# A change to a kernel

A Trainium2 kernel in raw Bass. Each change is traced through the code before it is run; then its result is given, and at the end why.

## The inputs

From the reference program:

~~~python
D_MODEL = 1024
BATCH = 1
SEQ = 256
DEPTH = 2
DEC_BATCH = 8
DEC_SEQ = 1
PAST_LEN = 2048
PAGE_SIZE = 128
D_CONV = D_MODEL // 2
CONV_W = 3
RET_HEADS = 4
RET_DK = 128
RET_DV = 128
D_RET = RET_HEADS * RET_DK
RET_CHUNK = 128
ROPE_BASE = 10000.0
D_FF = 3584
N_EXPERTS = 8
TOP_K = 2
D_EXPERT = 3584
D_PLE = 256
EPS = 1e-6
N_IN = 3 * D_CONV + 4 * D_RET + 2 * D_MODEL
N_DENSE = (DEPTH + 1) // 2
N_MOE = DEPTH // 2
kernel_name = "hybrid_conv_retention_moe_decoder_step"
_drawn_inputs = setup_inputs
def setup_inputs(seed: int = 0) -> dict:
    key = jax.random.key(seed)
    ks = jax.random.split(key, 32)
    f32 = jnp.float32
    nrm = lambda k, shape, scale: jax.random.normal(k, shape, f32) * scale
    gain = lambda k, shape: 1.0 + 0.02 * jax.random.normal(k, shape, f32)
    return {
        "x_prompt": nrm(ks[0], (BATCH, SEQ, D_MODEL), 1.0),
        "x_sample": nrm(ks[1], (DEC_BATCH, DEC_SEQ, D_MODEL), 1.0),
        "state_conv": nrm(ks[2], (DEPTH, DEC_BATCH, CONV_W - 1, D_CONV), 1.0),
        "state_ret": nrm(ks[3], (DEPTH, DEC_BATCH, RET_HEADS, RET_DK, RET_DV), 0.1),
        "p_prompt": nrm(ks[4], (DEPTH, BATCH, SEQ, D_PLE), 1.0),
        "p_sample": nrm(ks[5], (DEPTH, DEC_BATCH, DEC_SEQ, D_PLE), 1.0),
        "norm_mix_g": gain(ks[6], (DEPTH, D_MODEL)),
        "w_in": nrm(ks[7], (DEPTH, D_MODEL, N_IN), D_MODEL ** -0.5),
        "conv_w": nrm(ks[8], (DEPTH, CONV_W, D_CONV), CONV_W ** -0.5),
        "w_conv_out": nrm(ks[9], (DEPTH, D_CONV, D_MODEL), D_CONV ** -0.5),
        "w_ret_out": nrm(ks[10], (DEPTH, RET_HEADS * RET_DV, D_MODEL), (RET_HEADS * RET_DV) ** -0.5),
        "w_o": nrm(ks[11], (DEPTH, D_MODEL, D_MODEL), D_MODEL ** -0.5),
        "norm_ffn_g": gain(ks[12], (DEPTH, D_MODEL)),
        "w_dense_gu": nrm(ks[13], (N_DENSE, D_MODEL, 2 * D_FF), D_MODEL ** -0.5),
        "w_dense_down": nrm(ks[14], (N_DENSE, D_FF, D_MODEL), D_FF ** -0.5),
        "w_router": nrm(ks[15], (N_MOE, D_MODEL, N_EXPERTS), D_MODEL ** -0.5),
        "w_exp_gu": nrm(ks[16], (N_MOE, N_EXPERTS, D_MODEL, 2 * D_EXPERT), D_MODEL ** -0.5),
        "w_exp_down": nrm(ks[17], (N_MOE, N_EXPERTS, D_EXPERT, D_MODEL), D_EXPERT ** -0.5),
        "norm_ple_g": gain(ks[18], (DEPTH, D_MODEL)),
        "w_ple": nrm(ks[19], (DEPTH, D_PLE, D_MODEL), D_PLE ** -0.5),
        "w_ple_gate": nrm(ks[20], (DEPTH, D_MODEL, D_MODEL), D_MODEL ** -0.5),
        "norm_final_g": gain(ks[21], (D_MODEL,)),
    }
def setup_inputs(seed=0):
    import zlib
    import numpy as np
    out = dict(_drawn_inputs(seed))
    spreads = {}
    factors = {'norm_ple_g': 5.186, 'norm_final_g': 2.73}
    for name, (base, spread) in spreads.items():
        noise = np.random.default_rng([zlib.crc32(name.encode()), seed]).standard_normal(out[name].shape)
        drawn = base * np.exp(spread * noise) if base else spread * noise
        out[name] = __import__('jax').numpy.asarray(drawn.astype(out[name].dtype))
    for name, factor in factors.items():
        out[name] = (out[name] * factor).astype(out[name].dtype)
    return out
~~~

## The kernel

This version passes the check below. Parts that the changes do not touch are left out, as marked.

~~~python
import numpy as np
import concourse.bass as bass
from concourse import mybir
from contextlib import ExitStack
D = 1024
SEQ = 256
NB = 8
T = SEQ + NB
KT = D // 128
DC = 512
NH = 4
DK = 128
DR = NH * DK
DFF = 3584
# ... lines 15 to 19 left out
TT = 88
CH = 2048
RAW, CAST = 6, 3
AHEAD = 2
RING = 3
C_ID, C_ONE, C_CENT = 0, 128, 256
# ... lines 26 to 31 left out
NCONST = C_TRI + TT
GAMMA = [1.0 - 2.0 ** (-5.0 - h) for h in range(NH)]
def constants():
# ... lines 35 to 60 left out
def chunk_bases():
    b, at = [], 0
    for l in range(DEPTH):
# ... lines 64 to 69 left out
        at = s["pg"] + 4
# ... lines 71 to 77 left out
def tile_bases():
    b, at = [], 10
# ... lines 80 to 89 left out
TB = tile_bases()
NORM_OF = {("in", 0): 0, ("ffn", 0): 1, ("ple", 0): 2, ("in", 1): 3, ("ffn", 1): 4, ("ple", 1): 5}
GAIN = {0: 0, 3: 8, 1: 16, 4: 24, 2: 32, 5: 40, 6: 48}
CONVW = 56
def program(nc, A, O):
# ... lines 95 to 98 left out
    with es:
        def sb(name, shape, dt=F32):
            return es.enter_context(nc.sbuf_tensor(name, shape, dt))
        def sem(name):
            return es.enter_context(nc.semaphore(name))
        raw = sb("raw", [128, RAW, CH])
        whi = sb("whi", [128, CAST, CH], F32R)
        wlo = sb("wlo", [128, CAST, CH], F32R)
# ... lines 107 to 110 left out
        con = sb("con", [128, NCONST])
# ... lines 112 to 116 left out
        ub = sb("ub", [128, 4, 2 + SEQ])
# ... lines 118 to 127 left out
        PS = es.enter_context(nc.psum_tensor("PS", [128, 8, 512], F32))
# ... lines 129 to 141 left out
        xht = xh[:, :].rearrange("p (t c) -> p t c", c=T)
        xlt = xl[:, :].rearrange("p (t c) -> p t c", c=T)
        xtok = z[0:TT, 0:3 * D].rearrange("p (t f) -> p t f", t=3)
        ptok = scr[0:TT, 0:3 * 512].rearrange("p (t f) -> p t f", t=3)
# ... lines 146 to 159 left out
        gdiag = scr[:, 0:1024].rearrange("p (k c) -> p k c", k=KT)
# ... lines 161 to 182 left out
        raw_landed = [sem(f"raw_landed{i}") for i in range(RAW)]
        hi_done, lo_done, chunk_begun = sem("hi_done"), sem("lo_done"), sem("chunk_begun")
        in_con, in_id, in_x, in_wr = sem("in_con"), sem("in_id"), sem("in_x"), sem("in_wr")
        in_vec, in_crow, in_p, p_ready, p_lo = (sem("in_vec"), sem("in_crow"), sem("in_p"),
                                                sem("p_ready"), sem("p_lo"))
        tile_ready, tile_taken = sem("tile_ready"), sem("tile_taken")
        idr_done, pad_done = sem("idr_done"), sem("pad_done")
        p_hi = sem("p_hi")
        x_ready, xh_ready, xl_ready = sem("x_ready"), sem("xh_ready"), sem("xl_ready")
# ... lines 192 to 229 left out
            sem("out_right"), sem("out_sent"))
        sq2_ready, lgT_ready, lgT_done, count_ready = (sem("sq2_ready"), sem("lgT_ready"),
                                                       sem("lgT_done"), sem("count_ready"))
        sq_root = sb("sq_root", [128, T])
        nwt = sb("nwt", [128, T])
        epsb = sb("epsb", [128, 1])
        sgate = sb("sgate", [128, 1])
        eps_done, pprod = sem("eps_done"), sem("pprod")
        ms_ready = sem("ms_ready")
        def x_at(norm, j):
            if norm == 5:
                return moe_done, 1
            if norm in (3, 6):
# ... lines 243 to 248 stand in the diff
        block = es.enter_context(nc.Block())
        def ple_loads(sp, load, rows, l, turns):
            b = CB[l]
            for i in range(4):
                load(b["pg"] + i, rows(A["w_ple_gate"][l], 8)[:, :, 256 * i:256 * i + 256], turns)
        def moe_views():
            gu = A["w_exp_gu"].rearrange("o e (k p) n -> (o e) p k n", p=128)
            dn = A["w_exp_down"].rearrange("o e (k p) n -> (o e) p k n", p=128)
# ... lines 257 to 262 left out
        def moe_body_loads(sp, load, e, g0):
            c = CB[1]["ffn"] + 4
            up, down = moe_views()
            with sp.Fori(0, 6) as i:
# ... lines 267 to 270 left out
        def moe_boundary_loads(sp, load, done, ahead, g):
# ... lines 272 to 277 left out
        def moe_pass_loads(sp, load, ps):
            with sp.Fori(0, NE - 1) as e:
                g0 = (ps * NE + e) * MOE_TURNS
                moe_body_loads(sp, load, ds(e, 1), g0)
                moe_boundary_loads(sp, load, ds(e, 1), ds(e + 1, 1), g0 + 6)
            moe_body_loads(sp, load, slice(NE - 1, NE), (ps * NE + NE - 1) * MOE_TURNS)
# ... lines 284 to 287 left out
        def _(sp):
            def load(c, src, turns=0, width=CH):
                if not (isinstance(turns, int) and c + RAW * turns < RAW):
                    sp.wait_ge(lo_done, (turns - 1) * RAW + c + 1)
                k = src.shape[1] if len(src.shape) == 3 else 1
                dst = raw[:, c % RAW, 0:width].rearrange("p (k n) -> p k n", k=k)
                sp.dma_start(dst, src).then_inc(raw_landed[c % RAW], 16)
            sp.dma_start(con[:, 0:256], A["constants"][:, 0:256]).then_inc(in_id, 16)
            xp = A["x_prompt"].rearrange("b t f -> (b t) f")
            xs = A["x_sample"].rearrange("b t f -> (b t) f")
            sp.dma_start(xtok[:, 0:2, :], xp[0:2 * TT, :].rearrange("(i p) f -> p i f", p=TT)).then_inc(in_x, 16)
            sp.dma_start(xtok[0:SEQ - 2 * TT, 2, :], xp[2 * TT:SEQ, :]).then_inc(in_x, 16)
            sp.dma_start(xtok[SEQ - 2 * TT:TT, 2, :], xs).then_inc(in_x, 16)
            def rows(w, nk):
                return w.rearrange("(k p) n -> p k n", p=128)[:, 0:nk, :]
            for l in range(DEPTH):
                b = CB[l]
# ... lines 305 to 313 stand in the diff
                    with sp.Fori(0, 2) as it:
                        for s in range(6):
                            load(b["in"] + 2 + s, win[:, :, ds(it * 1536 + 512 + 256 * s, 256)], it)
                for i in range(2):
                    load(b["conv"] + i, rows(A["w_conv_out"][l], 4)[:, :, 512 * i:512 * i + 512])
                for i in range(8):
                    at = 3 * DC + 4 * DR + 256 * i
                    load(b["gate"] + i, win[:, :, at:at + 256])
                for i in range(2):
                    load(b["ret"] + i, rows(A["w_ret_out"][l], 4)[:, :, 512 * i:512 * i + 512])
                load(b["pw"], rows(A["w_ple"][l], 2))
                for i in range(4):
                    load(b["o"] + i, rows(A["w_o"][l], 8)[:, :, 256 * i:256 * i + 256])
                if l == 0:
                    gu = rows(A["w_dense_gu"][0], 8)
                    dn = A["w_dense_down"][0].rearrange("(k p) n -> p k n", p=128)
                    for hf in range(2):
# ... lines 331 to 333 left out
                        with sp.Fori(0, 2) as it:
                            for s in range(6):
                                at = (s % 2) * DFF + 1792 * hf + 256 * (1 + s // 2)
                                load(c0 + 2 + s, gu[:, :, ds(it * 768 + at, 256)], it)
# ... lines 338 to 340 left out
                    ple_loads(sp, load, rows, l, 0)
                else:
# ... lines 343 to 345 left out
                    moe_pass_loads(sp, load, 0)
                    sp.wait_ge(routed, 1)
                    n = sp.value_load(passes[0:1, 0:1], min_val=1, max_val=3)
                    with sp.If(n > 1):
                        with sp.Fori(1, n) as ps:
                            moe_boundary_loads(sp, load, slice(NE - 1, NE), slice(0, 1), ps * (NE * MOE_TURNS) - 1)
                            moe_pass_loads(sp, load, ps)
                    with sp.Else():
                        sp.nop()
                    for s in range(2):
                        load(b["ffn"] + 4 + s, down(slice(NE - 1, NE), s, 6), n * (NE * MOE_TURNS) - 1)
                    ple_loads(sp, load, rows, l, n * (NE * MOE_TURNS))
            for i in range(3):
                for hf, half in enumerate((out_left, out_right)):
                    cols = slice(512 * hf, 512 * hf + 512)
                    sp.wait_ge(half, i + 1)
                    if i < 2:
                        sp.dma_start(O["y_prompt"][0, TT * i:TT * i + TT, cols], xtok[:, i, cols]).then_inc(out_sent, 16)
                    else:
                        sp.dma_start(O["y_prompt"][0, 2 * TT:SEQ, cols], xtok[0:80, 2, cols]).then_inc(out_sent, 16)
                        sp.dma_start(O["y_sample"][:, 0, cols], xtok[80:88, 2, cols]).then_inc(out_sent, 16)
            sp.wait_ge(out_sent, 128)
        @block.gpsimd
        def _(pool):
# ... lines 370 to 374 left out
            def squares(norm):
                tiles = {0: 5, 5: 5, 6: 6}.get(norm, KT)
                for j in range(tiles):
                    pool.wait_ge(*x_at(norm, j))
                    if j == 0:
                        if norm not in (0, 5):
                            pool.wait_ge(stat_ready, turn_of(norm))
                        link(pool.tensor_tensor(sacc[:, :], x[:, 0, :], x[:, 0, :], ALU.mult))
                    else:
                        link(pool.tensor_tensor(sq[:, :], x[:, j, :], x[:, j, :], ALU.mult))
                        ins = pool.tensor_tensor(sacc[:, :], sacc[:, :], sq[:, :], ALU.add)
                        if j == tiles - 1:
                            ins.then_inc(sq_ready, 1)
                            pool.wait_ge(sq_ready, norm + 1)
                        else:
# ... lines 390 to 403 stand in the diff
                    pool.wait_ge(chunk_begun, CB[l]["in"] + 1)
                    pool.wait_ge(so_sent, 16 * l)
                    pool.wait_ge(cout_sent, 32 * l)
                def load_state(h):
                    r = 4 * l + h
# ... lines 409 to 411 left out
                    pool.dma_start(St[r % 2].rearrange("p (b e) -> p b e", b=8),
                                   A["state_ret"][l, :, h, :, :].rearrange("b d e -> d b e")).then_inc(s_in[r % 2], 16)
                load_state(0)
                load_state(1)
                pool.wait_ge(tile_taken, t["in"] + 12)
# ... lines 417 to 419 left out
                pool.tensor_tensor(ub[:, :, 2:2 + SEQ], CCt[:, :, 0:SEQ], CHt[:, :, 0:SEQ], ALU.mult).then_inc(u_ready, 1)
# ... lines 421 to 426 left out
                pool.tensor_copy(cbt[:, :, 0:2], ub[:, :, SEQ:SEQ + 2]).then_inc(pad_done, 1)
                pool.tensor_copy(new[:, :, :, 0], old[:, :, :, 1]).then_inc(pad_done, 1)
                pool.tensor_copy(new[:, :, :, 1], us[:, :, :]).then_inc(pad_done, 1)
                pool.wait_ge(pad_done, 1 + 3 * (l + 1))
# ... lines 431 to 450 left out
                for j in range(KT):
                    pool.wait_ge(tile_taken, t["ret"] + j + 1)
                    pool.tensor_tensor(zt[:, j, :], zt[:, j, :], zt[:, 16 + j, :], ALU.add).then_inc(m32, 1)
                squares(1 + 3 * l)
                if l == 0:
                    squares(2)
                    squares(3)
            squares(5)
            squares(6)
# ... lines 460 to 463 left out
        def dense_act(act, cast, root, split_x):
            b, t = CB[0], TB[0]
            def pair(q, c, tile, turns=0):
                gb = ffn_tiles(q)[0]
                cast(c + AHEAD, turns)
                act.wait_ge(tile_taken, tile + 2 + 12 * turns)
                nc.scalar.activation(gb, gb, ACT.Silu).then_inc(f_silu, 1)
                cast(c + 1 + AHEAD, turns)
            def hi(q, pos, turns=0):
                act.wait_ge(f_act, 1 + q + 3 * turns)
                dst = frt[:, ds(turns * 6 + 2 * pos, 2), :]
                nc.scalar.activation(dst, ffn_tiles(q)[2], ACT.Copy).then_inc(f_hi, 1)
            for hf in range(2):
                c0 = b["ffn"] + 22 * hf
                t0 = t[f"gu{hf}"]
                if hf == 0:
                    cast(c0 + AHEAD)
                    root(1)
                    act.wait_ge(tile_taken, t0 + 2)
# ... lines 483 to 486 left out
                with act.Fori(0, 2) as it:
# ... lines 488 to 496 left out
        def ple_act(act, cast, root, split_x, l, turns=0):
            b, t = CB[l], TB[l]
            last = l == DEPTH - 1
            norm = NORM_OF["ple", l]
            def sigmoids(i):
                for j in (2 * i, 2 * i + 1):
                    act.wait_ge(tile_taken, t["pg"] + j + 1)
# ... lines 504 to 516 left out
            if not last:
                act.wait_ge(tile_ready, t["pg"] + 8)
# ... lines 519 to 522 left out
        def moe_act(act, cast, root, split_x):
# ... lines 524 to 575 left out
            def item(it, back, fetch):
                group(it * 7, it * 7 + 1, back=back)
                with act.Fori(0, 4) as j:
# ... lines 579 to 593 left out
            with act.Fori(0, most) as before:
# ... lines 595 to 601 left out
            split_x(5)
            ple_act(act, cast, root, split_x, 1, n * (NE * MOE_TURNS))
# ... lines 604 to 608 left out
        def _(act):
            def cast(c, turns=0):
                act.wait_ge(raw_landed[c % RAW], 16 * (c // RAW + 1) + 16 * turns)
                if not (isinstance(turns, int) and c + RAW * turns < CAST):
                    act.wait_ge(chunk_begun, RAW * turns + c - CAST + 2)
                nc.scalar.activation(whi[:, c % CAST, :], raw[:, c % RAW, :], ACT.Copy).then_inc(hi_done, 1)
            def split_x(norm, tiles=range(KT)):
                for j in tiles:
                    act.wait_ge(*x_at(norm, j))
                    nc.scalar.activation(xht[:, j, :], x[:, j, :], ACT.Copy,
                                         scale=vec[:, GAIN[norm] + j:GAIN[norm] + j + 1]).then_inc(xh_ready, 1)
            def root(norm):
                k = turn_of(norm)
# ... lines 622 to 626 left out
            act.dma_start(vrow[0:16, :], A["norm_mix_g"].rearrange("l (k p) -> (l k) p", p=128)).then_inc(in_vec, 16)
            act.dma_start(vrow[16:32, :], A["norm_ffn_g"].rearrange("l (k p) -> (l k) p", p=128)).then_inc(in_vec, 16)
            act.dma_start(vrow[32:48, :], A["norm_ple_g"].rearrange("l (k p) -> (l k) p", p=128)).then_inc(in_vec, 16)
            act.dma_start(vrow[48:56, :], A["norm_final_g"].rearrange("(k p) -> k p", p=128)).then_inc(in_vec, 16)
            act.dma_start(wrow, A["conv_w"].rearrange("l w (k p) -> (l w k) p", p=128)).then_inc(in_crow, 16)
            act.dma_start(crow, A["state_conv"].rearrange("l b w c -> (b w) l c")).then_inc(in_crow, 16)
            act.wait_ge(in_id, 16)
# ... lines 634 to 642 stand in the diff
                mixn = NORM_OF["in", l]
                cast(b["in"] + AHEAD)
# ... lines 645 to 651 stand in the diff
                nc.scalar.activation(fr[:, 0:4 * T], CHt, ACT.Copy).then_inc(a_hi, 1)
                act.wait_ge(cbT_ready, l + 1)
                if l > 0:
                    act.wait_ge(cout_sent, 32 * l)
                    act.wait_ge(so_sent, 16 * l)
                nc.scalar.activation(cout, PS[0:18, 7, 0:512], ACT.Copy).then_inc(cout_ready, 1)
                def sigmoids(s):
                    for n in (2 * s - 4, 2 * s - 3):
                        act.wait_ge(tile_taken, t["gate"] + n + 1)
# ... lines 661 to 700 left out
                def take_pw(j):
                    p = t["pw"] + j
                    act.wait_ge(tile_ready, p + 1)
                    nc.scalar.activation(zt[:, 20 + j, :], PS[:, p % RING, 0:T], ACT.Copy).then_inc(tile_taken, 1)
# ... lines 705 to 708 left out
                act.wait_ge(tile_taken, t["pw"])
# ... lines 710 to 714 left out
                for j in range(3, KT):
                    take_pw(j)
                for i in range(4):
                    cast(b["o"] + i + AHEAD)
                    split_x(NORM_OF["ffn", l], range(max(2 * i - 1, 0), 2 * i + 1))
                split_x(NORM_OF["ffn", l], (7,))
                if l == 0:
                    dense_act(act, cast, root, split_x)
                    ple_act(act, cast, root, split_x, 0)
                else:
                    moe_act(act, cast, root, split_x)
# ... lines 726 to 729 left out
            for i in range(3):
                act.wait_ge(finT_ready, 1)
                nc.scalar.activation(xtok[:, i, 0:512], PS[0:TT, FIN_BANK[i][0], :], ACT.Copy,
                                     scale=frs[:, 1, i:i + 1]).then_inc(out_left, 1)
        def dense_dve(dve, v, cast, recip, take, split_x):
# ... lines 735 to 749 left out
            def product(q, p, turns=0):
                gb, ub_, ab = ffn_tiles(q)
                dve.wait_ge(f_silu, q + 1 + 3 * turns)
                dve.wait_ge(tile_taken, p + 4 + 12 * turns)
# ... lines 754 to 760 left out
            for hf in range(2):
# ... lines 762 to 768 left out
                for i in range(8):
# ... lines 770 to 773 left out
                    dve.wait_ge(tile_ready, p + 1)
                    v.tensor_tensor(x[:, i, :], PS[:, p % RING, 0:T], x[:, i, :], ALU.add).then_inc(tile_taken, 1)
                    dve.wait_ge(tile_taken, p + 1)
            split_x(16, 2, 7)
        def ple_dve(dve, v, cast, recip, take, split_x, l, turns=0):
# ... lines 779 to 801 left out
        def moe_dve(dve, v, cast, recip, take, split_x, link, n_chain, newton, more_squares):
# ... lines 803 to 952 left out
            def item(it, back, fetch):
                group(it * 7, it * 7 + 1, it, back, first=True)
                group(it * 7 + 1, it * 7 + 2, it, back, second=True)
                with dve.Fori(0, 3) as j:
# ... lines 957 to 971 left out
            with dve.Fori(0, most) as before:
# ... lines 973 to 979 left out
            scattered(last, range(KT), (5, 6, 2, 3, 4))
            dve.wait_ge(scat_taken, last * 8 + 8)
            dve.nop().then_inc(moe_done, 1)
            for j in range(KT):
                split_x(40, 5, j)
                if j == 4:
                    more_squares()
            ple_dve(dve, v, cast, recip, take, split_x, 1, n * (NE * MOE_TURNS))
        @block.vector
        def _(dve):
# ... lines 990 to 995 left out
            def cast(c, turns=0):
                dve.wait_ge(hi_done, RAW * turns + c + 1)
                v.tensor_tensor(wlo[:, c % CAST, :], raw[:, c % RAW, :],
                                whi[:, c % CAST, :].bitcast(F32), ALU.subtract).then_inc(lo_done, 1)
            def split_x(n8, norm, j):
                dve.wait_ge(xh_ready, n8 + j + 1)
                v.scalar_tensor_tensor(xlt[:, j, :], x[:, j, :], vec[:, GAIN[norm] + j:GAIN[norm] + j + 1],
                                       xht[:, j, :].bitcast(F32), ALU.mult, ALU.subtract).then_inc(xl_ready, 1)
# ... lines 1004 to 1010 left out
            def more_squares():
                v.tensor_tensor(nwt[:, :], x[:, 5, :], x[:, 5, :], ALU.mult).then_inc(dve_chain, 1)
                n_chain[0] += 1
                for j in (6, 7):
                    link(v.tensor_tensor(sq_root[:, :], x[:, j, :], x[:, j, :], ALU.mult))
                    ins = v.tensor_tensor(nwt[:, :], nwt[:, :], sq_root[:, :], ALU.add)
                    if j == 6:
                        link(ins)
                ins.then_inc(sq2_ready, 1)
            def recip(norm):
                k = turn_of(norm)
                dve.wait_ge(root_ready, k + 1)
                v.tensor_scalar(nwt[:, :], PS[:, 3, 0:T], 1.0 / D, EPS, ALU.mult, ALU.add).then_inc(ms_ready, 1)
                link(v.reciprocal(rstd[:, :], sq_root[:, :]))
                dve.wait_ge(ms_ready, k + 1)
                newton(rstd[:, :], nwt[:, :], rstd_ready)
# ... lines 1027 to 1050 stand in the diff
                def w_in(i):
                    cast(b["in"] + i + AHEAD)
                    if i == 0:
# ... lines 1054 to 1060 stand in the diff
                    def tab(a, lo):
                        return a[lo:lo + 64, :].unsqueeze(1).to_broadcast([64, 4, T])
                    if half == 0:
                        v.tensor_tensor(rtmp[0:64], X[64:128], tab(sin, 64), ALU.mult).then_inc(dve_chain, 1)
                        n_chain[0] += 1
                        link(v.tensor_tensor(rtmp[64:128], X[0:64], tab(sin, 0), ALU.mult))
# ... lines 1067 to 1071 left out
                def conv(tap):
                    for j in range(4):
                        w = vec[:, CONVW + 12 * l + 4 * tap + j:CONVW + 12 * l + 4 * tap + j + 1]
                        yp, ys = CCt[:, j, 0:SEQ], CCt[:, j, SEQ:T]
                        if tap == 2:
                            v.tensor_scalar(yp, ub[:, j, 2:2 + SEQ], w, None, ALU.mult).then_inc(dve_chain, 1)
                            ins = v.tensor_scalar(ys, us[:, j, :], w, None, ALU.mult)
                        else:
                            v.scalar_tensor_tensor(yp, ub[:, j, tap:tap + SEQ], w, yp, ALU.mult, ALU.add).then_inc(dve_chain, 1)
# ... lines 1081 to 1084 left out
                for i in range(14):
                    w_in(i)
                    if i in (6, 7, 8):
                        if i == 6:
                            dve.wait_ge(u_ready, 2 * l + 2)
                        conv(8 - i)
# ... lines 1091 to 1096 stand in the diff
                dve.wait_ge(a_hi, l + 1)
                v.tensor_tensor(fr[:, 4 * T:8 * T].rearrange("p (k t) -> p k t", k=4), CHt,
                                frt[:, 0:4, :].bitcast(F32), ALU.subtract).then_inc(a_lo, 1)
                def gated(s):
                    for n in (2 * s - 4, 2 * s - 3):
                        dve.wait_ge(gsig, 16 * l + n + 1)
                        v.tensor_tensor(zt[:, n, :], zt[:, n, :], gate_tile(n), ALU.mult).then_inc(a_gated, 1)
                for s in range(SLOTS):
# ... lines 1105 to 1144 left out
                    if s < 2:
                        for j in range(4 * s, 4 * s + 4):
                            p = t["conv"] + j
                            dve.wait_ge(tile_ready, p + 1)
                            v.tensor_copy(zt[:, j, :], PS[:, p % RING, 0:T]).then_inc(tile_taken, 1)
# ... lines 1150 to 1157 left out
                for i in range(2):
                    for j in range(4 * i, 4 * i + 4):
# ... lines 1160 to 1164 left out
                        dve.wait_ge(tile_ready, p + 1)
                        v.tensor_tensor(rg_, PS[:, p % RING, 0:T], rg_, ALU.mult).then_inc(tile_taken, 1)
# ... lines 1167 to 1171 left out
                dve.wait_ge(tile_taken, t["o"])
                fn = NORM_OF["ffn", l]
                for i in range(4):
                    cast(b["o"] + i + AHEAD)
                    if i > 0:
                        split_x(8 * (1 + 3 * l), fn, 2 * i - 1)
                    for j in (2 * i, 2 * i + 1):
                        p = t["o"] + j
                        dve.wait_ge(tile_ready, p + 1)
                        v.tensor_tensor(x[:, j, :], PS[:, p % RING, 0:T], x[:, j, :], ALU.add).then_inc(tile_taken, 1)
                        dve.wait_ge(tile_taken, p + 1)
# ... lines 1183 to 1200 left out
        def x_split(n8):
            return xl_ready, [n8 + k + 1 for k in range(KT)]
# ... lines 1203 to 1205 left out
        def ple_pe(pe, chunk, stat, l, turns=0):
            b, t = CB[l], TB[l]
            for i in range(4):
                chunk(b["pg"] + i, t["pg"] + 2 * i, 8, 2, xht, xlt, turns=turns,
                      each=(x_split({0: 16, 1: 40}[l]) if i == 0 else None),
                      norm=2 if (l, i) == (0, 0) else None)
                if (l, i) == (1, 0):
                    stat(5)
        def moe_pe(pe, ready, three, chunk, stat):
            mm = nc.tensor.matmul
# ... lines 1216 to 1218 left out
            for k in range(KT):
                pe.wait_ge(xl_ready, 32 + k + 1)
# ... lines 1221 to 1230 left out
            def places():
# ... lines 1232 to 1238 left out
                pe.wait_ge(tile_taken, TB[1]["o"] + 8)
# ... lines 1240 to 1267 left out
            def up(c, s, bank, turns, done=None):
                ready(c + s, turns)
                for k in range(4):
                    kk = 4 * s + k
                    wh = whi[:, (c + s) % CAST, 512 * k:512 * k + 512]
                    wl = wlo[:, (c + s) % CAST, 512 * k:512 * k + 512]
                    ins = mm(PS[:, bank, :], gh[:, 128 * kk:128 * kk + 128], wh, start=kk == 0, stop=False)
                    if k == 0:
                        ins.then_inc(chunk_begun, 1)
# ... lines 1277 to 1280 left out
            def down(c, turns, first, last):
                for s in range(2):
                    ready(c + s, turns)
                    for k in range(2):
# ... lines 1285 to 1287 left out
                        for h in range(2):
                            at = 1024 * k + 512 * h
                            wh, wl = whi[:, (c + s) % CAST, at:at + 512], wlo[:, (c + s) % CAST, at:at + 512]
                            ins = mm(PS[:, h, :], ah, wh, start=first and kk == 0, stop=False)
                            if k == 0 and h == 0:
                                ins.then_inc(chunk_begun, 1)
# ... lines 1294 to 1302 left out
            def scatter(it, tiles, banks=(5, 6)):
                for j in tiles:
# ... lines 1305 to 1308 left out
                    mm(out, yl[:, 128 * j:128 * j + 128], selT, start=False, stop=True).then_inc(scat_ready, 1)
# ... lines 1310 to 1348 left out
            def item(it, back, fetch):
                group(it * 7, it * 7 + 1, it, back, first=True)
                group(it * 7 + 1, it * 7 + 2, it, back, second=True)
                with pe.Fori(0, 3) as j:
# ... lines 1353 to 1374 left out
            with pe.Fori(0, most) as before:
# ... lines 1376 to 1382 left out
            scatter(last, range(KT), (5, 6, 2, 3, 4))
            pe.wait_ge(moe_done, 1)
            ple_pe(pe, chunk, stat, 1, n * (NE * MOE_TURNS))
        @block.tensor
        def _(pe):
            mm = nc.tensor.matmul
            def ready(c, turns=0):
                pe.wait_ge(lo_done, RAW * turns + c + 1)
            def free(p, turns12=0):
                if p >= RING:
                    pe.wait_ge(tile_taken, p - RING + 1 + turns12)
                return PS[:, p % RING, 0:T]
            def three(out, wh, wl, ah, al, first, last, begins=False):
                ins = mm(out, wh, ah, start=first, stop=False)
                if begins:
                    ins.then_inc(chunk_begun, 1)
                mm(out, wh, al, start=False, stop=False)
                return mm(out, wl, ah, start=False, stop=last)
            def chunk(c, p, nk, nt, ah, al, turns=0, turns12=0, each=None, norm=None):
                ready(c, turns)
                W = nt * 128
                for n in range(nt):
                    out = free(p + n, turns12)
                    for k in range(nk):
                        if each is not None and n == 0:
                            pe.wait_ge(each[0], each[1][k])
                        at = k * W + n * 128
                        ins = three(out, whi[:, c % CAST, at:at + 128], wlo[:, c % CAST, at:at + 128],
                                    ah[:, k, :], al[:, k, :], k == 0, k == nk - 1, n == 0 and k == 0)
# ... lines 1412 to 1417 stand in the diff
                    pe.wait_ge(ms_ready, turn_of(norm))
                shared = norm in (0, 5)
                if shared:
                    pe.wait_ge(sq2_ready, 1 + norm // 5)
                    mm(PS[:, 3, 0:T], ones, nwt[:, :], start=True, stop=False)
                mm(PS[:, 3, 0:T], ones, sacc[:, :], start=not shared, stop=True).then_inc(stat_ready, 1)
            pe.wait_ge(in_id, 16)
            pe.wait_ge(in_vec, 64)
            nc.tensor.transpose(PS[:, 0, 0:56], vrow, con[0:56, C_ID:C_ID + 56]).then_inc(tile_ready, 1)
            pe.wait_ge(in_x, 48)
            for j in range(KT):
                out = free(1 + j)
                for i in range(3):
                    ins = nc.tensor.transpose(out[:, TT * i:TT * i + TT], xtok[:, i, 128 * j:128 * j + 128],
                                              con[0:TT, C_ID:C_ID + TT])
                ins.then_inc(tile_ready, 1)
            pe.wait_ge(in_crow, 32)
            free(9)
            nc.tensor.transpose(PS[:, 9 % RING, 128:152], wrow, con[0:24, C_ID:C_ID + 24])
            for l in range(DEPTH):
                for k in range(4):
                    ins = nc.tensor.transpose(PS[:, 9 % RING, (4 * l + k) * 16:(4 * l + k) * 16 + 16],
                                              crow[:, l, 128 * k:128 * k + 128], con[0:16, C_ID:C_ID + 16])
# ... lines 1441 to 1461 stand in the diff
                for k in range(4):
                    ins = nc.tensor.transpose(PS[0:18, 7, 128 * k:128 * k + 128], cbt[:, k, :], ident)
                ins.then_inc(cbT_ready, 1)
                pe.wait_ge(rope_ready, 2 * l + 2)
                pe.wait_ge(tile_taken, t["in"] + 24)
                for s in range(SLOTS):
                    if s > 0 and s <= NH:
# ... lines 1469 to 1476 left out
                        def outer(hf):
                            mm(PS[:, 7, :].rearrange("p (b e) -> p b e", b=4), kss, vd[:, 4 * hf:4 * hf + 4, :],
                               start=True, stop=True).then_inc(kv_outer, 1)
                        outer(0)
                        for i in range(2):
                            mm(PS[:, 5, 384:512], ktok[:, 128 * i:128 * i + 128], vtok[:, 128 * i:128 * i + 128],
                               start=i == 0, stop=i == 1)
                        pe.wait_ge(sc_ready, 2 * r + 2)
                        mm(PS[:, 5, 0:256], vtok[:, 0:128], sc[:, 0:256], start=True, stop=False, skip_group_check=True)
                        mm(PS[:, 5, 128:256], vtok[:, 128:256], sc[:, 256:384], start=False, stop=True,
# ... lines 1487 to 1489 left out
                    if s < NH + 2:
# ... lines 1491 to 1496 left out
                        if s >= 2:
                            r = 4 * l + s - 2
                            pe.wait_ge(s_new, 2 * r + 2)
                            for i in range(NB):
                                ins = mm(PS[:, 3, 384 + i:385 + i], St[r % 2][:, 128 * i:128 * i + 128],
                                         Qt[:, s - 2, SEQ + i:SEQ + i + 1], start=True, stop=True)
                        ins.then_inc(bank3_ready, 1)
                    if s < NH:
# ... lines 1505 to 1507 left out
                        mm(PS[:, 4, 0:256], Kt[:, s, 0:128], Qt[:, s, 0:256], start=True, stop=True)
                        mm(PS[:, 4, 256:384], Kt[:, s, 128:256], Qt[:, s, 128:256], start=True, stop=True).then_inc(score_ready, 1)
                    if s == 6:
                        pe.wait_ge(os_taken, 4 * l + 4)
                        pe.wait_ge(o_taken, 4 * l + 4)
                        for h in range(NH):
                            ins = mm(PS[:, 4 + h, 0:T], centre, Qt[:, h, :], start=True, stop=True)
                        ins.then_inc(cent_ready, 1)
                    if s == 7:
                        pe.wait_ge(osq_ready, l + 1)
                        for h in range(NH):
                            for i in range(3):
                                ins = mm(PS[0:TT, 3, 3 * h + i:3 * h + i + 1], rtmp[:, h, TT * i:TT * i + TT],
                                         ones[:, 0:1], start=True, stop=True)
                        ins.then_inc(var_ready, 1)
                    if s == 8:
                        pe.wait_ge(diag_ready, l + 1)
                        for h in range(NH):
                            ins = mm(PS[:, 4 + h, 0:T], ones[0:TT, :], diag[:, 3 * h:3 * h + 3, :], start=True, stop=True)
                        ins.then_inc(rsb_ready, 1)
                    if s < 2:
                        if s == 0:
                            pe.wait_ge(a_lo, l + 1)
                        chunk(b["conv"] + s, t["conv"] + 4 * s, 4, 4, frt[:, 0:4, :], frt[:, 4:8, :])
                    else:
                        chunk(b["gate"] + s - 2, t["gate"] + 2 * s - 4, 8, 2, xht, xlt)
                pe.wait_ge(r_lo, l + 1)
                for i in range(2):
                    chunk(b["ret"] + i, t["ret"] + 4 * i, 4, 4, frt[:, 0:4, :], frt[:, 4:8, :])
                pw_pe(chunk, l)
                for i in range(4):
                    chunk(b["o"] + i, t["o"] + 2 * i, 8, 2, frt[:, 8:16, :], frt[:, 16:24, :],
                          each=(m_lo, [8 * l + k + 1 for k in range(8)]) if i == 0 else None)
                if l == 0:
                    for hf in range(2):
# ... lines 1543 to 1551 left out
                        for i in range(8):
                            chunk(c0 + 14 + i, t[f"down{hf}"] + i, 14, 1, frt[:, 0:14, :], frt[:, 14:28, :],
                                  each=(f_lo, [7 * hf + k // 2 + 1 for k in range(14)]) if i == 0 else None)
# ... lines 1555 to 1557 left out
            pe.wait_ge(gdiag_done, KT)
            pe.wait_ge(ms_ready, 5)
            pe.wait_ge(tile_taken, TB[1]["pg"] + 8)
# ... lines 1561 to 1580 left out
def kernel(**inputs):
# ... lines 1582 to 1584 left out
    arrays, A, O = {}, {}, {}
    given = {name: np.ascontiguousarray(inputs[name]) for name in _INS}
    given["constants"] = constants()
    for name, a in given.items():
        arrays[f"in_{name}"] = a
        A[name] = nc.dram_tensor(f"in_{name}", a.shape, mybir.dt.from_np(a.dtype), kind="ExternalInput").ap()
    for name, shape in _OUTS:
        O[name] = nc.dram_tensor(f"out_{name}", shape, mybir.dt.float32, kind="ExternalOutput").ap()
# ... lines 1593 to 1595 left out
~~~

## The check

Each version is built for the chip and then run in the instruction-level simulator with its race detector on. The run must end, and the outputs must be finite and agree with the reference within bounds. A version can fail by a data race, a semaphore race, a deadlock, NaN or inf, wrong values, a read of memory that it has not written, or a refusal by the build. The simulator fills memory that was never written with NaN and refuses most reads of bytes that still belong to an earlier tile. The race detector takes semaphore waits and drains, with what follows from them, as order. Queue order serves between TensorE's matmuls and transposes, except in the row-tile case below; on another engine it does not order a compute instruction's write after an earlier compute instruction's read, whatever the distance. It also counts as data races, when nothing orders them, two engines on one PSUM bank and 32-partition quadrant, reads included; two matmuls from different row tiles of one tiling mode into one bank and quadrant; and two Pool instructions in which different Q7 cores both read or both write the same 16 partitions, the cores being counted from each operand's start partition. A wait on an engine's compute instruction covers its earlier compute instructions. Most reads of SBUF or PSUM bytes last written under another tensor's name are refused, padding included.

## Change 1, to the kernel above

~~~diff
--- before.py
+++ after.py
@@ -243,6 +243,9 @@
                 return x_ready, 8 * (norm // 3 - 1) + j + 1
             base = {0: 1, 1: TB[0]["o"], 2: TB[0]["down1"], 4: TB[1]["o"]}[norm]
             return tile_taken, base + j + 1
+        IN_BANK = {TB[0]["in"] + 3: 4, TB[0]["in"] + 4: 5, TB[0]["in"] + 5: 6}
+        def in_bank(p):
+            return IN_BANK.get(p, p % RING)
         def turn_of(norm):
             return norm if norm < 4 else norm - 1
         assert nc.sbuf_base <= fr_at, (nc.sbuf_base, fr_at)
@@ -305,9 +308,13 @@
                 win = rows(A["w_in"][l], 8)
                 if l == 0:
                     for i in range(14):
+                        if i < 2:
+                            sp.wait_ge(in_x, 16 + 32 * i)
+                        elif i < RAW:
+                            sp.wait_ge(raw_landed[i - 2], 16)
+                        if i == 4:
+                            sp.dma_start(con[:, 256:], A["constants"][:, 256:]).then_inc(in_con, 16)
                         load(b["in"] + i, win[:, :, 256 * i:256 * i + 256])
-                        if i == 1:
-                            sp.dma_start(con[:, 256:], A["constants"][:, 256:]).then_inc(in_con, 16)
                 else:
                     for i in range(2):
                         load(b["in"] + i, win[:, :, 256 * i:256 * i + 256])
@@ -390,14 +397,14 @@
                             link(ins)
             pp = A["p_prompt"].rearrange("l b t f -> (b t) l f")
             ps_ = A["p_sample"].rearrange("l b t f -> (b t) l f")
+            pool.memset(ub[:, :, 0:2], 0.0).then_inc(pad_done, 1)
+            pool.wait_ge(pad_done, 1)
+            squares(0)
             for i in range(2):
                 pool.dma_start(ptok[:, i, :].rearrange("p (l f) -> p l f", l=2), pp[TT * i:TT * i + TT]).then_inc(in_p, 16)
             pool.dma_start(ptok[0:80, 2, :].rearrange("p (l f) -> p l f", l=2), pp[2 * TT:SEQ]).then_inc(in_p, 16)
             pool.dma_start(ptok[80:88, 2, :].rearrange("p (l f) -> p l f", l=2), ps_).then_inc(in_p, 16)
             pool.dma_start(wrr[:, :].rearrange("p (k n) -> p k n", n=NE), A["w_router"][0].rearrange("(k p) n -> p k n", p=128)).then_inc(in_wr, 16)
-            pool.memset(ub[:, :, 0:2], 0.0).then_inc(pad_done, 1)
-            pool.wait_ge(pad_done, 1)
-            squares(0)
             for l in range(DEPTH):
                 t = TB[l]
                 if l > 0:
@@ -634,9 +641,9 @@
             nc.scalar.activation(idr[:, :], ident, ACT.Copy).then_inc(idr_done, 1)
             act.wait_ge(eps_done, 1)
             act.wait_ge(tile_taken, 1)
-            split_x(0, range(0, 1))
+            split_x(0, range(0, 4))
             cast(0)
-            split_x(0, range(1, 8))
+            split_x(0, range(4, 8))
             cast(1)
             for l in range(DEPTH):
                 b, t = CB[l], TB[l]
@@ -645,7 +652,7 @@
                 root(mixn)
                 for i in range(1, 14):
                     cast(b["in"] + i + AHEAD)
-                    if l == 0 and i == 2:
+                    if l == 0 and i == 5:
                         act.wait_ge(p_ready, 1)
                         nc.scalar.activation(ph[:, :, :], PS[:, 4:8, 0:T], ACT.Copy).then_inc(p_hi, 1)
                 act.wait_ge(a32, l + 1)
@@ -1027,24 +1034,27 @@
                 dve.wait_ge(rstd_ready, k + 1)
             def take(p, dst, in1, op=ALU.mult, turns12=0):
                 dve.wait_ge(tile_ready, p + 1 + turns12)
-                v.tensor_tensor(dst, PS[:, p % RING, 0:T], in1, op).then_inc(tile_taken, 1)
+                v.tensor_tensor(dst, PS[:, in_bank(p), 0:T], in1, op).then_inc(tile_taken, 1)
             v.memset(epsb[:, :], EPS).then_inc(eps_done, 1)
             dve.wait_ge(tile_ready, 1)
             v.tensor_copy(vec[:, 0:56], PS[:, 0, 0:56]).then_inc(tile_taken, 1)
+            def first_split(j):
+                dve.wait_ge(tile_taken, 2 + j)
+                split_x(0, 0, j)
             for j in range(KT):
                 dve.wait_ge(tile_ready, 2 + j)
                 v.tensor_copy(x[:, j, :], PS[:, (1 + j) % RING, 0:T]).then_inc(tile_taken, 1)
-                dve.wait_ge(tile_taken, 2 + j)
-            cast(0)
-            for j in range(KT):
-                split_x(0, 0, j)
-            more_squares()
+                if j >= 2:
+                    first_split(j - 2)
+            first_split(6)
+            first_split(7)
             dve.wait_ge(tile_ready, 10)
             v.tensor_copy(vec[:, 56:80], PS[:, 9 % RING, 128:152]).then_inc(dve_chain, 1)
             n_chain[0] += 1
             v.tensor_copy(cst[:, :, :, :].rearrange("p l k c -> p (l k c)"), PS[:, 9 % RING, 0:128]).then_inc(tile_taken, 1)
+            cast(0)
+            more_squares()
             cast(1)
-            dve.wait_ge(in_con, 16)
             for l in range(DEPTH):
                 b, t = CB[l], TB[l]
                 mixn = NORM_OF["in", l]
@@ -1054,7 +1064,7 @@
                         recip(mixn)
                     for s in range(2):
                         take(t["in"] + 2 * i + s, zt[:, 2 * i + s, :], rstd[:, :])
-                    if l == 0 and i == 2:
+                    if l == 0 and i == 5:
                         dve.wait_ge(p_hi, 1)
                         v.tensor_tensor(pl[:, :, :], PS[:, 4:8, 0:T], ph[:, :, :].bitcast(F32), ALU.subtract).then_inc(p_lo, 1)
                 def rope(X, half, n):
@@ -1091,6 +1101,8 @@
                         if i == 8:
                             dve.nop().then_inc(y_conv, 1)
                     elif i in (9, 10):
+                        if l == 0 and i == 9:
+                            dve.wait_ge(in_con, 16)
                         rope(Qt, i - 9, 2 * l + 1)
                     elif i in (11, 12):
                         rope(Kt, i - 11, 2 * l + 2)
@@ -1412,6 +1424,54 @@
                     ins.then_inc(tile_ready, 1)
                     if n == 0 and norm is not None:
                         stat(norm)
+            def tiles_hi(c, p, ks, ns):
+                for k in ks:
+                    for n in ns:
+                        at = 256 * k + 128 * n
+                        wh = whi[:, c % CAST, at:at + 128]
+                        ins = mm(PS[:, in_bank(p + n), 0:T], wh, xht[:, k, :], start=k == 0, stop=False)
+                        if k == 0 and n == 0:
+                            ins.then_inc(chunk_begun, 1)
+                        mm(PS[:, in_bank(p + n), 0:T], wh, xlt[:, k, :], start=False, stop=False)
+            def tile_lo(c, p, n):
+                for k in range(KT):
+                    at = 256 * k + 128 * n
+                    ins = mm(PS[:, in_bank(p + n), 0:T], wlo[:, c % CAST, at:at + 128], xht[:, k, :],
+                             start=False, stop=k == KT - 1)
+                ins.then_inc(tile_ready, 1)
+            def first_in():
+                p = TB[0]["in"]
+                free(p)
+                free(p + 1)
+                pe.wait_ge(hi_done, 1)
+                for k in range(KT):
+                    pe.wait_ge(xl_ready, k + 1)
+                    tiles_hi(0, p, (k,), (0, 1))
+                ready(0)
+                tile_lo(0, p, 0)
+                tile_lo(0, p, 1)
+                stat(0)
+                free(p + 2)
+                pe.wait_ge(hi_done, 2)
+                tiles_hi(1, p + 2, range(KT), (0,))
+                tiles_hi(1, p + 2, range(KT), (1,))
+                ready(1)
+                tile_lo(1, p + 2, 0)
+                tile_lo(1, p + 2, 1)
+            def in_chunk(i):
+                p = TB[0]["in"] + 2 * i
+                ready(i)
+                for n in range(2):
+                    if i in (3, 4) and 2 * i + n < 9:
+                        pe.wait_ge(tile_taken, TB[0]["in"] + 2 * i + n - 5)
+                    elif i > 2:
+                        pe.wait_ge(tile_taken, p + n - RING + 1)
+                    for k in range(KT):
+                        at = 256 * k + 128 * n
+                        ins = three(PS[:, in_bank(p + n), 0:T], whi[:, i % CAST, at:at + 128],
+                                    wlo[:, i % CAST, at:at + 128], xht[:, k, :], xlt[:, k, :], k == 0, k == KT - 1,
+                                    n == 0 and k == 0)
+                    ins.then_inc(tile_ready, 1)
             def stat(norm):
                 pe.wait_ge(sq_ready, norm + 1)
                 if norm > 0:
@@ -1441,21 +1501,25 @@
             ins.then_inc(tile_ready, 1)
             for l in range(DEPTH):
                 b, t = CB[l], TB[l]
-                chunk(b["in"], t["in"], 8, 2, xht, xlt, each=x_split(24 * l),
-                      norm=3 if l == 1 else None)
                 if l == 0:
-                    stat(0)
-                chunk(b["in"] + 1, t["in"] + 2, 8, 2, xht, xlt)
-                if l == 0:
-                    pe.wait_ge(in_p, 64)
-                    for j in range(4):
-                        for i in range(3):
-                            ins = nc.tensor.transpose(PS[:, 4 + j, TT * i:TT * i + TT], ptok[:, i, 128 * j:128 * j + 128],
-                                                      con[0:TT, C_ID:C_ID + TT])
-                    ins.then_inc(p_ready, 1)
-                with pe.Fori(0, 2) as it:
-                    for s in range(6):
-                        chunk(b["in"] + 2 + s, t["in"] + 4 + 2 * s, 8, 2, xht, xlt, turns=it, turns12=12 * it)
+                    first_in()
+                    for i in range(2, 14):
+                        in_chunk(i)
+                        if i == 4:
+                            pe.wait_ge(in_p, 64)
+                            pe.wait_ge(tile_taken, t["in"] + 6)
+                            for j in range(4):
+                                for k in range(3):
+                                    ins = nc.tensor.transpose(PS[:, 4 + j, TT * k:TT * k + TT],
+                                                              ptok[:, k, 128 * j:128 * j + 128],
+                                                              con[0:TT, C_ID:C_ID + TT])
+                            ins.then_inc(p_ready, 1)
+                else:
+                    chunk(b["in"], t["in"], 8, 2, xht, xlt, each=x_split(24), norm=3)
+                    chunk(b["in"] + 1, t["in"] + 2, 8, 2, xht, xlt)
+                    with pe.Fori(0, 2) as it:
+                        for s in range(6):
+                            chunk(b["in"] + 2 + s, t["in"] + 4 + 2 * s, 8, 2, xht, xlt, turns=it, turns12=12 * it)
                 pe.wait_ge(ms_ready, turn_of(NORM_OF["in", l]) + 1)
                 pe.wait_ge(cbt_ready, l + 1)
                 pe.wait_ge(p_lo, 1)
~~~

### Trace

1. Hunks in order.
 - `IN_BANK`/`in_bank`: layer 0 tiles 13, 14, 15 map to PSUM banks 4, 5, 6 (`TB[0]["in"]` is 10); every other tile keeps p % 3.
 - SP: new waits on `in_x` (16, 48) and `raw_landed[i-2]`; the `con[:, 256:]` load moves to i == 4.
 - Pool: the memset and `squares(0)` now precede the p and router loads.
 - ACT: four splits come before `cast(0)`; the `ph` copy moves from i == 2 to 5.
 - DVE: `take` uses `in_bank`; splits are interleaved with the x copies; `cast(0)` and `more_squares` move after tile 9; the `pl` subtract moves to i == 5; the `in_con` wait moves to i == 9.
 - PE: `tiles_hi`, `tile_lo`, `first_in` and `in_chunk` are added; the p transposes move after chunk 4; layer 1 keeps the old path.

2. Banks, first tiles. `free(10)` waits for `tile_taken` 8, so tile 7 has left bank 1. `free(11)` waits for 9, so tile 8 has left bank 2. `free(12)` waits for 10, so tile 9 has left bank 0. Tile 13 in bank 4 and tiles 14 and 15 in banks 5 and 6 are first uses, so the missing wait at i == 2 costs nothing.

3. Banks, later tiles. For i = 3, the values are 10+6-5 = 11 (tile 10 has left bank 1) and 12 (tile 11 has left bank 2). For i = 4, n = 0 the value is 13, and tile 12 has left bank 0. For n = 1, 2i+n = 9 takes the other branch: 19-3+1 = 17, so tile 16 has left bank 1. Chunk 5 waits for 18 and 19, which match tiles 17 and 18. The last, tile 37 in bank 1, waits for 35, so tile 34 has left it. All agree.

4. Could the p transposes overwrite tiles 13 to 15? `pe.wait_ge(tile_taken, t["in"] + 6)` is 16, so tile 15 has been taken. Bank 7 has no earlier user, and `pe.wait_ge(p_lo, 1)` still precedes the bank 7 transposes.

5. Accumulation. In chunk 0 two groups are open, in banks 1 and 2. Each has its own `start=k == 0`, and a `first_mm` clears only its own 2 KiB bank, as the Trainium skill's PSUM page states. `tile_lo` closes each with stop at k = 7. Each tile receives hi·xh, hi·xl and lo·xh for all eight k, the same products as `three`.

6. `chunk_begun` count. Chunk 0 increments once, at k = 0, n = 0. Chunk 1 increments in its first call only, since the second has n = 1. `cast(3)` waits for 2, which follows `tile_lo` of chunk 0 on PE. Slots of `whi` and `wlo` are therefore reused only after their readers.

7. Is there a cycle at the start? PE reaches `ready(0)`, needing DVE's `cast(0)`. That follows tile 9, which PE transposed before `first_in`. DVE's `first_split(4)` needs `xh_ready` 5, behind ACT's `cast(0)`, which needs only `raw_landed[0]`. `stat(0)` needs `sq2_ready` after DVE's `cast(0)`, and Pool's squares need only `tile_taken` up to 6. No cycle.

8. Is there a cycle around i == 5? ACT's `cast(7)` needs `chunk_begun` 6, meaning chunk 5 has begun. PE raised `p_ready` before that. Chunk 5 needs `lo_done` 6, given by DVE's `w_in(3)`. DVE waits on `p_hi` only after taking tiles 20 and 21, and ACT supplies `p_hi` right after `cast(7)`. It advances.

9. DVE reads. `first_split(j)` waits for `tile_taken` 2+j, which covers x[j] and the earlier `vec` write. The wait for 9 in `first_split(7)` covers x 5 to 7 before `more_squares`. The `vec[:, 56:80]` copy keeps its chain increment, and the count stays in program order.

10. `in_con`. The printed reader on DVE is the rope at i == 9, where the new wait stands. PE uses `centre` after `rope_ready`. `ones` and `ident` lie in columns 0 to 255 under `in_id`. Other readers of the tables are in left-out lines and are not judged.

11. Pool's moved DMAs. PE reads `ptok` only after `in_p` 64, the total of four DMAs. The router load keeps its own semaphore. Whether `load_state` has a wait is in left-out lines.

12. SP pacing: `raw_landed[i-2]` at 16 for i = 2 to 5. Each slot has had exactly one DMA, and the next on slot 0 is chunk 6, issued later by the same SP. One producer, so the value has one meaning.

13. SP pacing: `in_x`. Three DMAs are issued back to back: `xp[0:2 * TT, :]`, the 80-row rest and `xs`, each `.then_inc(in_x, 16)`. Nothing separates them. Then at i = 0 `sp.wait_ge(in_x, 16 + 32 * i)` waits for 16 with all three in flight and a possible total of 48. Which increment meets it? Any of the three completions may, or a mix of engine increments. The Trainium skill's DMA page says that completion is not FIFO per issuing engine, and that with two DMAs in flight on one semaphore an intermediate threshold can pass before the first has landed. Sharing the SP queue gives no order.

14. Does anything close this? The former only printed wait, PE's `pe.wait_ge(in_x, 48)`, asks for the full total, as do `in_p` 64, `in_vec` 64, `in_crow` 32 and `out_sent` 128. Weight slots have one semaphore each. The 16 wait is the one printed place with a partial threshold over several unordered DMAs. SP reads no x data after it, so no values go wrong: the load goes to `raw[:, 0]`, which x does not share. The data is harmless, but the semaphore condition itself is ambiguous, which the check counts separately. The later wait for 48 is sound.

15. Weighing. Banks, accumulation, slot reuse, data order and progress all close on printed lines. What remains is the `in_x` wait for 16, met early in SP's program on every schedule, where different increments can satisfy it. The forecast is a semaphore race there. The doubt is whether the detector treats DMAs of one queue as ordered, or ignores a wait used only for pacing.

Verdict before the run: it fails with a semaphore race (chance of passing: 30 in 100).

### Result

The version failed with a semaphore race.

~~~text
SemaphoreRace: SP (I-59) waits for semaphore $111 in_x >= 16, which can be met by SP (I-55) (incremented it to 16) and also by SP (I-57) (incremented it to 48): on hardware the wait may pass after either.
~~~

## Why change 1 failed

Another version passed the same check. Against the failing version:

~~~diff
--- before.py
+++ after.py
@@ -235,7 +235,7 @@
         epsb = sb("epsb", [128, 1])
         sgate = sb("sgate", [128, 1])
         eps_done, pprod = sem("eps_done"), sem("pprod")
-        ms_ready = sem("ms_ready")
+        ms_ready, in_x0 = sem("ms_ready"), sem("in_x0")
         def x_at(norm, j):
             if norm == 5:
                 return moe_done, 1
@@ -298,7 +298,7 @@
             sp.dma_start(con[:, 0:256], A["constants"][:, 0:256]).then_inc(in_id, 16)
             xp = A["x_prompt"].rearrange("b t f -> (b t) f")
             xs = A["x_sample"].rearrange("b t f -> (b t) f")
-            sp.dma_start(xtok[:, 0:2, :], xp[0:2 * TT, :].rearrange("(i p) f -> p i f", p=TT)).then_inc(in_x, 16)
+            sp.dma_start(xtok[:, 0:2, :], xp[0:2 * TT, :].rearrange("(i p) f -> p i f", p=TT)).then_inc(in_x0, 16)
             sp.dma_start(xtok[0:SEQ - 2 * TT, 2, :], xp[2 * TT:SEQ, :]).then_inc(in_x, 16)
             sp.dma_start(xtok[SEQ - 2 * TT:TT, 2, :], xs).then_inc(in_x, 16)
             def rows(w, nk):
@@ -309,7 +309,7 @@
                 if l == 0:
                     for i in range(14):
                         if i < 2:
-                            sp.wait_ge(in_x, 16 + 32 * i)
+                            sp.wait_ge(*((in_x, 32) if i else (in_x0, 16)))
                         elif i < RAW:
                             sp.wait_ge(raw_landed[i - 2], 16)
                         if i == 4:
@@ -1484,7 +1484,8 @@
             pe.wait_ge(in_id, 16)
             pe.wait_ge(in_vec, 64)
             nc.tensor.transpose(PS[:, 0, 0:56], vrow, con[0:56, C_ID:C_ID + 56]).then_inc(tile_ready, 1)
-            pe.wait_ge(in_x, 48)
+            pe.wait_ge(in_x0, 16)
+            pe.wait_ge(in_x, 32)
             for j in range(KT):
                 out = free(1 + j)
                 for i in range(3):
~~~

The cause is the added `sp.wait_ge(in_x, 16 + 32 * i)`. At i = 0 it asks for 16 on `in_x`. By then SP has issued three x loads with no wait between them, each ending in `.then_inc(in_x, 16)`, a total of 48. The message says that I-55 (to 16) and I-57 (to 48) can both meet the wait. These are likely the first and third x loads, and I-59 the new wait.

The deciding rule is in the message: a wait must not be open to different increments, where one that it did not count is ordered neither after the wait nor after those it counted. The skill page on DMA gives the hardware ground: completion is not FIFO per issuing engine, and a partial total over transfers in flight together on one semaphore says nothing of which one landed. At i = 1 the value is 48, the full total, so that wait is unambiguous.

The repair puts the first load on `in_x0`, making 16 its full count. The other two keep `in_x`, and 32 is their full count, both on SP and in PE's `pe.wait_ge(in_x0, 16)` with `pe.wait_ge(in_x, 32)`. This cures the ambiguity.

The ambiguity exists on hardware too, as the message says, but on the printed lines no wrong value follows from it. The wait merely paces weight loads into `raw`, SP reads no x data behind it, and in the failing version PE still waited for all 48 before reading `xtok`. An early pass would change only timing (not run).

On a chip. Only the checker objects to this; by the code and the pages no harm to the result on a chip follows (not run).

The trace in hindsight. The forecast was right. Step 13 decided it: three unordered loads, a possible total of 48, and a wait for 16. Step 14 rightly separated harmless data from an ambiguous wait. The message names two of the three loads that step 13 allowed. The recounts agree: free waits 8, 9 and 10; bank waits 11, 12, 13 and 17; `cast(7)` at `chunk_begun` 6; `p_ready` behind `tile_taken` 16. The result settles the doubt whether the detector orders the completions of DMAs of one queue or excuses a pacing wait: it does neither. The passing version keeps the new bank map and moved splits, which supports steps 2 to 9. Steps 10 and 11 left the table readers and the waits of `load_state` open because those lines are left out.

To carry over. When a change adds a wait on a DMA semaphore, even one only for pacing, compare its threshold with the sum of all increments that can be in flight by then. A partial total over DMAs from one queue with no wait between them identifies none of them, so a transfer to be awaited alone among them needs its own semaphore.
